# A change to a kernel

A Trainium2 kernel in raw Bass. Each change is traced through the code before it is run; then its result is given, and at the end why.

## The inputs

From the reference program:

~~~python
D_MODEL = 1024
BATCH = 1
SEQ = 256
DEPTH = 2
N_MIXERS = 2
N_GLA_LAYERS = (DEPTH + 1) // 2
N_SB_LAYERS = DEPTH // 2
D_FF = 2816
EPS = 1e-6
GLA_HEADS = 4
GLA_DK = D_MODEL // 2
GLA_DV = D_MODEL
GLA_HK = GLA_DK // GLA_HEADS
GLA_HV = GLA_DV // GLA_HEADS
GLA_GATE_RANK = 16
GLA_GATE_TAU = 16.0
GLA_CHUNK = 64
GLA_IN_COLS = GLA_DK + GLA_DK + GLA_DV + GLA_DV + GLA_GATE_RANK
SB_HEADS = 16
SB_HD = D_MODEL // SB_HEADS
SB_QBLOCK = 128
SB_IN_COLS = 3 * D_MODEL
DEPTH_2 = 1
N_META = 16
NORM_EPS = 1e-6
SSM_WIDTH = D_MODEL // 2
SSM_GROUP = 16
SSM_GROUPS = SSM_WIDTH // SSM_GROUP
SSM_STATE = 64
ML_WIDTH = D_MODEL
ML_HEADS = 4
ML_HEAD_DIM = ML_WIDTH // ML_HEADS
ML_CHUNK = 64
ML_CONV = 4
ML_QKV_BLOCK = 4
PEER_HEADS = 8
PEER_NKEYS = 128
PEER_EXPERTS = PEER_NKEYS * PEER_NKEYS
PEER_TOPK = 16
PEER_QDIM = 256
PEER_HALF = PEER_QDIM // 2
PEER_TOKEN_BLOCK = 256
IN_COLS = SSM_WIDTH + 2 * ML_WIDTH + 2 * D_MODEL
_drawn_inputs = setup_inputs
def setup_inputs(seed=0):
    out = dict(first_inputs(seed))
    for name, value in second_inputs(seed + 1).items():
        if name != "x":
            out[name + "_2"] = value
    return out
def setup_inputs(seed=0):
    import zlib
    import numpy as np
    out = dict(_drawn_inputs(seed))
    spreads = {}
    factors = {'ffn2_norm': 3.636,
     'gla_o_norm': 3.187,
     'ssm_a_re_2': 64.0,
     'ssm_a_im_2': 40.656,
     'ssm_log_dt_2': 42.64,
     'ssm_b_re_2': 51.456,
     'ssm_b_im_2': 51.44,
     'ssm_c_re_2': 53.32,
     'ssm_c_im_2': 53.64,
     'ssm_w_glu_2': 10.582,
     'ssm_b_glu_2': 178.587,
     'ml_conv_b_2': 3.092,
     'ml_norm_g_2': 4.697,
     'norm2_g_2': 5.113,
     'final_norm_g_2': 21.953,
     'ml_skip_2': 3.249}
    for name, (base, spread) in spreads.items():
        noise = np.random.default_rng([zlib.crc32(name.encode()), seed]).standard_normal(out[name].shape)
        drawn = base * np.exp(spread * noise) if base else spread * noise
        out[name] = __import__('jax').numpy.asarray(drawn.astype(out[name].dtype))
    for name, factor in factors.items():
        out[name] = (out[name] * factor).astype(out[name].dtype)
    return out
~~~

## The kernel

This version passes the check below. Parts that the changes do not touch are left out, as marked.

~~~python
from contextlib import ExitStack
import numpy as np
import concourse.bass as bass
from concourse import mybir
F32 = mybir.dt.float32
BF16 = mybir.dt.bfloat16
F32R = mybir.dt.float32r
U32 = mybir.dt.uint32
ACT = mybir.ActivationFunctionType
ALU = mybir.AluOpType
AX_X = mybir.AxisListType.X
P = 128
D = 1024
DC = D // P
SEQ = 256
META = 16
TOK = SEQ + META
DFF = 2816
FT = DFF // P
GLA_H, GLA_K, GLA_V, GLA_RANK, GLA_C = 4, 128, 256, 16, 64
GLA_B = SEQ // GLA_C
# ... lines 22 to 27 stand in the diff
PE_SLOTS = 8
EPS = 1e-6
EXP_AND_LN = "natural_log_exp_and_others"
TWO_PI = 2 * np.pi
ROUND = 12582912.0
RAW = 6
SPLIT = 4
# ... lines 35 to 46 left out
AT, PACKETS = packet_plan()
SMALL = {}
# ... lines 49 to 56 left out
    SMALL[_name] = (_n, _width)
# ... lines 58 to 61 left out
class Counted:
    def __init__(self, sem):
        self.sem, self.n = sem, 0
    def __call__(self, ins):
        self.n += 1
        return ins.then_inc(self.sem, 1)
    def settle(self, eng):
        eng.wait_ge(self.sem, self.n)
# ... lines 70 to 84 left out
def spread(ap, n):
    return ap.unsqueeze(2).to_broadcast([ap.shape[0], ap.shape[1], n])
def bcast(ap, n):
    return ap.unsqueeze(1).to_broadcast([ap.shape[0], n, ap.shape[1]])
def raw_slot(k, n):
    return k.raw[:, n % RAW, :]
def parts_of(k, n):
    return k.split[:, n % SPLIT, 0, :], k.split[:, n % SPLIT, 1, :]
# ... lines 93 to 98 left out
def mm_packet(k, pe, n, out, t0=0, T=SEQ, kc=DC, col=0, width=128):
# ... lines 100 to 104 left out
def refill(k, act, n, i=None):
    m = n + SPLIT
    if i is None:
        if m >= PACKETS:
            return
        act.wait_ge(k.tile_done, n + 1)
        act.wait_ge(k.landed[m % RAW], 16 * (m // RAW + 1))
    else:
        act.wait_ge(k.tile_done, i * BODY + (n + 1))
        act.wait_ge(k.landed[m % RAW], i * (16 * BODY // RAW) + 16 * (m // RAW + 1))
    act.activation(parts_of(k, m)[0], raw_slot(k, m), ACT.Copy).then_inc(k.hi_done, 1)
def split(k, dve, c, src, t0=0, T=SEQ):
    k.dve(dve.tensor_copy(k.xs[:, 0, c, t0:t0 + T], src))
    k.dve.settle(dve)
    return dve.tensor_tensor(k.xs[:, 1, c, t0:t0 + T], src, k.xs[:, 0, c, t0:t0 + T].bitcast(F32), ALU.subtract)
def stage_end(k, eng, who):
    k.stage[who] += 1
    eng.drain().then_inc(k.stage_sem[who], 1)
# ... lines 123 to 132 stand in the diff
        return
    act.wait_ge(k.ss_ready, r + 1)
    act.activation(k.rms[:, 0:T], k.ps[:, 7, 0:T], ACT.Sqrt, bias=k.eps, scale=1.0 / D).then_inc(k.rms_ready, 1)
def norm_pe(k, pe, r, T=SEQ):
    for c in range(DC):
        if c % 4 == 0:
            pe.wait_ge(k.sq_ready, 2 * r + c // 4 + 1)
        last = pe.matmul(k.ps[:, 7, 0:T], k.ones, k.sq[:, c, 0:T], start=(c == 0), stop=(c == DC - 1))
    last.then_inc(k.ss_ready, 1)
def norm_low(k, dve, q, x, gain, T=SEQ, t0=0):
    for c in range(DC):
        g = k.small["gains"][:, gain * DC + c:gain * DC + c + 1]
        dve.wait_ge(k.xh_ready, DC * q + c + 1)
        dve.scalar_tensor_tensor(out=k.xs[:, 1, c, t0:t0 + T], in0=x[:, c, :], scalar=g,
                                 in1=k.xs[:, 0, c, t0:t0 + T].bitcast(F32), op0=ALU.mult, op1=ALU.subtract
                                 ).then_inc(k.xl_ready, 1)
def norm_rstd(k, dve, r, T=SEQ):
# ... lines 150 to 152 left out
def columns_pe(k, pe, q):
# ... lines 154 to 157 left out
    last.then_inc(k.col_ss, 1)
def columns_act(k, act, q):
    act.wait_ge(k.col_ss, q + 1)
    act.activation(k.rcol, k.ps[:, 5:7, 0], ACT.Sqrt, bias=k.eps, scale=1.0 / D).then_inc(k.col_rms, 1)
def columns_dve(k, dve, q, ready=None):
    dve.wait_ge(k.col_rms, q + 1)
# ... lines 164 to 166 left out
    else:
        dve.reciprocal(k.rcol, k.rcol).then_inc(ready, 1)
        dve.wait_ge(ready, 1)
class Tiles:
    def __init__(self, k, engs):
        self.k, self.engs, self.base = k, engs, (k.dve_tiles, k.act_tiles)
# ... lines 173 to 177 left out
    def wait_emptied(self, pe, n):
        if self.engs[n] == "D":
            pe.wait_ge(self.k.dve_emptied, self.base[0] + self.engs[:n + 1].count("D"))
        else:
            pe.wait_ge(self.k.act_emptied, self.base[1] + self.engs[:n + 1].count("A"))
# ... lines 183 to 194 stand in the diff
        k.dve(dve.memset(k.ones, 1.0))
        k.dve(dve.memset(k.one_col, 1.0))
        k.dve(dve.memset(k.neg_ones, -1.0))
        k.dve(dve.memset(k.zero_bf, 0.0))
        k.dve(dve.memset(k.ones_row, 1.0))
    @block.gpsimd
    def _(pool):
        k.pool(pool.memset(k.ident, 1.0))
        k.pool(pool.memset(k.keep_ge, 1.0))
        k.pool(pool.memset(k.keep_gt, 1.0))
        k.pool(pool.memset(k.neg_tri, -1.0))
        k.pool(pool.memset(k.head_row, 1.0))
        k.pool(pool.memset(k.block4, 1.0))
        k.pool(pool.iota(k.iota16, pattern=[[0, 16], [1, 16]], base=0, channel_multiplier=0,
                         allow_small_or_imprecise_dtypes=True))
        k.pool.settle(pool)
        k.pool(pool.affine_select(out=k.ident, in_=k.ident, compare_op=ALU.is_equal, fill=0.0, base=0,
                                  pattern=[[1, P]], channel_multiplier=-1))
        k.pool(pool.affine_select(out=k.keep_ge, in_=k.keep_ge, compare_op=ALU.is_ge, fill=0.0, base=0,
                                  pattern=[[1, P]], channel_multiplier=-1))
        k.pool(pool.affine_select(out=k.keep_gt, in_=k.keep_gt, compare_op=ALU.is_gt, fill=0.0, base=0,
                                  pattern=[[1, P]], channel_multiplier=-1))
        k.pool(pool.affine_select(out=k.neg_tri, in_=k.neg_tri, compare_op=ALU.is_ge, fill=0.0, base=0,
                                  pattern=[[-1, P]], channel_multiplier=1))
        k.pool(pool.affine_select(out=k.head_row, in_=k.head_row, compare_op=ALU.is_equal, fill=0.0, base=0,
                                  pattern=[[1, ML_H], [0, P]], channel_multiplier=-1))
        k.pool(pool.affine_select(out=k.block4, in_=k.block4, compare_op=ALU.is_ge, fill=0.0, base=0,
                                  pattern=[[-4, 32]], channel_multiplier=1))
        k.pool.settle(pool)
        k.pool(pool.affine_select(out=k.block4, in_=k.block4, compare_op=ALU.is_ge, fill=0.0, base=3,
                                  pattern=[[4, 32]], channel_multiplier=-1))
    @block.gpsimd
    def _(pool):
        pool.engine_nop().then_inc(k.consts_made, 1)
    for engine in (block.scalar, block.vector, block.tensor):
        engine(lambda e: e.wait_ge(k.consts_made, 1))
    all_end(k, block)
def all_end(k, block):
    block.scalar(lambda e: stage_end(k, e, "act"))
    block.vector(lambda e: stage_end(k, e, "dve"))
    block.tensor(lambda e: stage_end(k, e, "pe"))
# ... lines 236 to 243 stand in the diff
                sp.wait_ge(k.lo_done, (i - 1) * RAW + (s + 1))
                sp.dma_start(k.raw[:, s, :], wstream[bass.ds(i * RAW + s, 1)].rearrange("a p m -> p (a m)")
                             ).then_inc(k.landed[s], 16)
        for n in range(full * RAW, PACKETS):
            sp.wait_ge(k.lo_done, n - RAW + 1)
            sp.dma_start(k.raw[:, n % RAW, :], wstream[n]).then_inc(k.landed[n % RAW], 16)
def low_parts(k, block, first, last):
    @block.gpsimd
    def _(pool):
        def one(n, i=None):
            pool.wait_ge(k.hi_done, n + 1 if i is None else i * BODY + (n + 1))
            hi, lo = parts_of(k, n)
            pool.tensor_tensor(lo, raw_slot(k, n), hi.bitcast(F32), ALU.subtract).then_inc(k.lo_done, 1)
        turns = (last - first) // BODY
        if turns > 1:
            with pool.Fori(0, turns) as i:
                for j in range(BODY):
# ... lines 261 to 358 stand in the diff
    k.norms += 1
    k.early += 1
    gate_ps, up_ps = [k.ps[:, 4 + b, 0:SEQ] for b in range(2)], [k.ps[:, 6 + b, 0:SEQ] for b in range(2)]
    y = k.ps[:, 0:4, :]
# ... lines 363 to 369 stand in the diff
        refill(k, act, packet)
        one(0, base + 1)
        refill(k, act, packet + 1)
        refill(k, act, packet + 2)
        one(1, base + 2)
        refill(k, act, packet + 3)
        refill(k, act, packet + 4)
        with act.Fori(0, (FT - 2) // 4) as i:
            for j in range(4):
                n = packet + 5 + 3 * j
                refill(k, act, n, i)
                one(j % 2, i * 4 + (base + 3 + j))
                refill(k, act, n + 1, i)
                refill(k, act, n + 2, i)
        refill(k, act, packet + 3 * FT - 1)
    @block.vector
    def _(dve):
        norm_low(k, dve, e, x, gain)
        norm_rstd(k, dve, r)
        def one(b, f, n_gate, n_up, first=False):
            dve.wait_ge(k.tile_done, n_gate)
            if not first:
                dve.wait_ge(k.silu_ready, f - 2)
            dve.tensor_tensor(k.gate_t[:, b, :], gate_ps[b], k.rstd[:, 0:SEQ], ALU.mult).then_inc(k.gate_ready, 1)
            dve.wait_ge(k.tile_done, n_up)
            dve.wait_ge(k.silu_ready, f)
            h, hh, hl = k.gate_s[:, b, :], k.h[:, b, 0, :], k.h[:, b, 1, :]
            dve.tensor_tensor(h, h, up_ps[b], ALU.mult).then_inc(k.h_made, 1)
            dve.wait_ge(k.h_made, f)
            dve.tensor_copy(hh, h).then_inc(k.h_high, 1)
            dve.wait_ge(k.h_high, f)
            dve.tensor_tensor(hl, h, hh.bitcast(F32), ALU.subtract).then_inc(k.h_ready, 1)
        one(0, base + 1, packet + 1, packet + 2, first=True)
        one(1, base + 2, packet + 3, packet + 4, first=True)
        with dve.Fori(0, (FT - 2) // 4) as i:
            for j in range(4):
                n = packet + 5 + 3 * j
                one(j % 2, i * 4 + (base + 3 + j), i * BODY + (n + 1), i * BODY + (n + 2))
        dve.wait_ge(k.h_ready, base + FT)
# ... lines 409 to 425 stand in the diff
            for c in range(DC):
                if first:
                    pe.wait_ge(k.xl_ready, DC * e + c + 1)
                last = matmul3(pe, (gate_ps, up_ps)[w][b], hi[:, c, :], lo[:, c, :],
                               k.xs[:, 0, c, 0:SEQ], k.xs[:, 1, c, 0:SEQ], c == 0, c == DC - 1)
            last.then_inc(k.tile_done, 1)
        def down(b, n, wait, f, stop=False):
            pe.wait_ge(k.h_ready, f)
            pe.wait_ge(k.lo_done, wait)
            hi, lo = parts_of(k, n)
            for c in range(DC):
                last = matmul3(pe, y[:, c // 2, (c % 2) * SEQ:(c % 2 + 1) * SEQ], hi[:, c * P:(c + 1) * P],
                               lo[:, c * P:(c + 1) * P], k.h[:, b, 0, :], k.h[:, b, 1, :], False, stop,
# ... lines 439 to 444 stand in the diff
        pe.wait_ge(k.rms_ready, r + 1)
        half(1, 1, packet + 3, packet + 4)
        down(0, packet + 4, packet + 5, base + 1)
        with pe.Fori(0, (FT - 2) // 4) as i:
            for j in range(4):
                n = packet + 5 + 3 * j
                pe.wait_ge(k.h_ready, i * 4 + (base + 1 + j))
                half(0, j % 2, n, i * BODY + (n + 1))
                half(1, j % 2, n + 1, i * BODY + (n + 2))
# ... lines 454 to 460 stand in the diff
    def _(pe):
        for n in range(8):
            if n == 0:
                pe.wait_ge(ready, count)
            tiles.wait_free(pe, n)
            wait_packet(k, pe, packet + n)
            mm_packet(k, pe, packet + n, k.ps[:, n % 4, 0:SEQ]).then_inc(k.tile_done, 1)
    @block.scalar
    def _(act):
        for n in range(8):
            refill(k, act, packet + n)
    @block.vector
    def _(dve):
        for n in range(8):
# ... lines 475 to 481 stand in the diff
            free()
        wait_packet(k, pe, n0 + j)
        hi, lo = (p.rearrange("p (c m) -> p c m", c=2) for p in parts_of(k, n0 + j))
# ... lines 485 to 489 left out
        last.then_inc(k.tile_done, 1)
def gated_linear_attention(k, block, gain):
    x = k.x[:, :, META:TOK]
    sm, ps = k.small, k.ps
# ... lines 494 to 514 left out
    osq = k.arena.t[:, zb_at:zb_at + 2 * H * SEQ].rearrange("p (h t) -> p h t", h=H)
    rms = take(H, SEQ)
# ... lines 517 to 522 stand in the diff
        columns_act(k, act, cq)
        for n in range(3):
# ... lines 525 to 542 left out
        for n in range(8):
            refill(k, act, p0 + 16 + n)
            act.wait_ge(k.dve_emptied, tiles.base[0] + 13 + n)
# ... lines 546 to 554 left out
    def _(dve):
# ... lines 556 to 573 left out
        rstd = k.rstd[:, 0:SEQ]
        for n in range(4):
            dve.wait_ge(k.tile_done, p0 + n + 1)
            dve.scalar_tensor_tensor(out=qs[:, n, :], in0=ps[:, n % 4, 0:SEQ], scalar=GLA_K ** -0.5, in1=rstd,
                                     op0=ALU.mult, op1=ALU.mult).then_inc(k.dve_emptied, 1)
# ... lines 579 to 638 left out
    def _(pe):
# ... lines 640 to 661 left out
        for half in range(2):
            def free():
                for t in range(2):
                    tiles.wait_free(pe, 8 + 2 * half + t)
# ... lines 666 to 696 left out
        for h in range(H):
            pe.wait_ge(k.gla_sq, h + 1)
            if h == 0:
                for n in range(16, 20):
                    tiles.wait_emptied(pe, n)
# ... lines 702 to 707 left out
    k.arena.at = mark
def stick_breaking(k, block, gain):
# ... lines 710 to 720 left out
    tiles = Tiles(k, ["D"] * 20)
    p0 = AT["sb_in"]
    N3 = 3 * P
    diag = lambda a: a.rearrange("p (j t) -> p j t", j=3)[:, 0:3:2, :]
# ... lines 725 to 734 stand in the diff
                b = ps[:, 4 + h % 2, 0:N3]
                a = ab[:, h % 2, :]
                act.wait_ge(k.sb_z, h + 1)
                if h >= 2:
                    act.wait_ge(k.sb_sp, h - 1)
                k.act(act.activation(a, b, ACT.Abs))
                k.act.settle(act)
                k.act(act.activation(a, a, ACT.Exp, scale=-1.0))
                k.act.settle(act)
                act.activation(a, a, ACT.Ln, bias=k.one_col).then_inc(k.sb_ln, 1)
            if h >= 1:
                g = h - 1
                act.wait_ge(k.sb_log, g + 1)
                if g >= 2:
                    act.wait_ge(k.sb_av, g - 1)
# ... lines 750 to 755 stand in the diff
        rstd = k.rstd[:, 0:SEQ]
        for n in range(16):
            dve.wait_ge(k.tile_done, p0 + n + 1)
            if n < 8:
                i = dve.scalar_tensor_tensor(out=qs[:, n, :], in0=ps[:, n % 4, 0:SEQ], scalar=SB_D ** -0.5, in1=rstd,
                                             op0=ALU.mult, op1=ALU.mult)
# ... lines 762 to 772 stand in the diff
                if h >= 2:
                    dve.wait_ge(k.sb_log, h - 1)
                s = spl[:, h % 2, :]
                k.dve(dve.scalar_tensor_tensor(out=s, in0=ps[:, 4 + h % 2, 0:N3], scalar=0.0, in1=ab[:, h % 2, :],
                                               op0=ALU.max, op1=ALU.add))
# ... lines 778 to 785 left out
            if h >= 2 and (h - 2) % 2 == 1:
                g = h - 2
                dve.wait_ge(k.sb_av, g + 1)
                split(k, dve, g // 2, ps[:, 6 + (g // 2) % 2, 0:SEQ]).then_inc(k.mix_ready, 1)
    @block.tensor
    def _(pe):
        pe.wait_ge(k.xl_ready, DC * (e0 + 1))
        for n in range(16):
            tiles.wait_free(pe, n)
            wait_packet(k, pe, p0 + n)
            mm_packet(k, pe, p0 + n, ps[:, n % 4, 0:SEQ]).then_inc(k.tile_done, 1)
# ... lines 797 to 799 left out
        for half in range(2):
            def free():
                for t in range(2):
                    tiles.wait_free(pe, 16 + 2 * half + t)
            wide_packets(k, pe, p0 + 16 + 4 * half, (2 * half, 2 * half + 1), free)
        tiles.wait_emptied(pe, 19)
        pe.wait_ge(k.col_rms, cq + 1)
        for h in range(SB_H + 2):
# ... lines 808 to 824 left out
            if h >= 2:
                g = h - 2
                pe.wait_ge(k.sb_w, g + 1)
                if g >= 4 and g % 2 == 0:
                    pe.wait_ge(k.mix_ready, k.mixes + g // 2 - 1)
# ... lines 830 to 832 left out
                pe.matmul(b[:, 0:SEQ], v(0), w[:, g % 2, 0:SEQ], start=True, stop=False, skip_group_check=True)
                pe.matmul(b[:, P:SEQ], v(1), w[:, g % 2, SEQ:N3], start=False, stop=True, skip_group_check=True
                          ).then_inc(k.sb_av, 1)
    k.mixes += DC
# ... lines 837 to 842 stand in the diff
    block.scalar(lambda act: norm_act(k, act, r, x, None))
    block.tensor(lambda pe: norm_pe(k, pe, r))
    @block.vector
    def _(dve):
        norm_rstd(k, dve, r)
        for c in range(DC):
            g = k.small["gains"][:, gain * DC + c:gain * DC + c + 1]
            dve.scalar_tensor_tensor(out=x[:, c, :], in0=x[:, c, :], scalar=g, in1=k.rstd[:, 0:SEQ],
                                     op0=ALU.mult, op1=ALU.mult)
    all_end(k, block)
def input_and_states(k, block, gain):
    ps, sm = k.ps, k.small
# ... lines 855 to 862 left out
    bim = sm["b_im"].rearrange("p (j m) -> p j m", j=4)
    cre = sm["c_re"].rearrange("p (c m) -> p c m", c=S5_C)
    cim = sm["c_im"].rearrange("p (c m) -> p c m", c=S5_C)
    ec, es = k.s5_ec, k.s5_es
    p0, pg, po = AT["w_in"], AT["s5_glu"], AT["s5_out"]
    tiles = Tiles(k, ["D"] * 36)
    bank = (0, 1, 2, 7)
# ... lines 870 to 876 stand in the diff
            if n >= 13:
                act.wait_ge(k.dve_emptied, tiles.base[0] + n)
                s = k.sig[:, n - 13, :]
                act.activation(s, s, ACT.Sigmoid)
        act.wait_ge(k.dve_emptied, tiles.base[0] + 36)
        s = k.sig[:, 23, :]
        act.activation(s, s, ACT.Sigmoid).then_inc(k.sig_made, 1)
        for j in range(4):
            act.wait_ge(k.s5_y, j + 1)
            act.activation(y[:, j, :], y[:, j, :], ACT.Gelu_apprx_tanh).then_inc(k.s5_gelu, 1)
        act.preload_act_table(ACT.Sigmoid)
        for j in range(4):
            act.wait_ge(k.tile_done, pg + j // 2 + 1)
            if j % 2 == 0:
                refill(k, act, pg + j // 2)
            act.activation(yg[:, j, :], ps[:, j, 0:SEQ], ACT.Sigmoid, bias=sm["b_glu"][:, j:j + 1]
                           ).then_inc(k.s5_sig, 1)
        for n in range(4):
            refill(k, act, po + n)
# ... lines 896 to 902 stand in the diff
        def empty(n):
            dve.wait_ge(k.tile_done, p0 + n + 1)
            b = ps[:, bank[n % 4], :]
            if n < 12:
                dst = k.u[:, n, :] if n < 4 else k.xm[:, n - 4, 3:3 + TOK]
                dve.tensor_tensor(dst, b[:, 0:TOK], k.rstd, ALU.mult).then_inc(k.dve_emptied, 1)
            else:
                dve.tensor_tensor(k.sig[:, n - 12, :], b[:, 0:SEQ], k.rstd[:, META:TOK], ALU.mult
                                  ).then_inc(k.dve_emptied, 1)
        for n in range(4):
            empty(n)
        for c in range(S5_C):
            b = c % 2
            br, bi = ps[:, 3, 0:TOK], ps[:, 4, 0:TOK]
            dve.wait_ge(k.s5_bu, c + 1)
            if c:
                dve.wait_ge(k.s5_h, c)
# ... lines 920 to 922 left out
            dve.tensor_tensor(t4[:, 3, :], br, es[:, c, :], ALU.mult).then_inc(k.s5_bu_used, 1)
            k.dve.settle(dve)
            dve.wait_ge(k.s5_bu_used, c + 1)
# ... lines 926 to 939 left out
            if c >= 2:
                dve.wait_ge(k.s5_cu, c - 1)
            k.dve(dve.tensor_tensor(hh[:, b, 0, :], t4[:, 0, :], t4[:, 1, :], ALU.subtract))
            k.dve.settle(dve)
            dve.scalar_tensor_tensor(out=hh[:, b, 1, :], in0=t4[:, 2, :], scalar=-1.0, in1=t4[:, 3, :],
                                     op0=ALU.mult, op1=ALU.subtract).then_inc(k.s5_h, 1)
            if c % 4 == 3:
                j = c // 4
                dve.wait_ge(k.s5_cu, c + 1)
                dve.scalar_tensor_tensor(out=y[:, j, :], in0=k.u[:, j, META:TOK], scalar=sm["s5_d"][:, j:j + 1],
                                         in1=y_ps[j], op0=ALU.mult, op1=ALU.add).then_inc(k.s5_y, 1)
        dve.wait_ge(k.s5_h, S5_C)
        convolve(k, dve, 0)
        for j in range(4):
            dve.wait_ge(k.s5_gelu, j + 1)
            split(k, dve, j, y[:, j, :]).then_inc(k.s5_ys, 1)
        for c in range(1, 4):
            convolve(k, dve, c)
        dve.wait_ge(k.tile_done, pg + 2)
        for j in range(4):
            dve.wait_ge(k.s5_sig, j + 1)
# ... lines 961 to 971 left out
    def _(pe):
        def tile(n):
# ... lines 974 to 977 left out
            t0, T = (0, TOK) if n < 12 else (META, SEQ)
# ... lines 979 to 1027 left out
    k.arena.at = mark
# ... lines 1029 to 1044 left out
def mlstm(k, block):
    ps, sm = k.ps, k.small
# ... lines 1047 to 1049 left out
    k.arena.at = k.xc_end
# ... lines 1051 to 1070 left out
    def _(act):
# ... lines 1072 to 1104 left out
    def _(dve):
        for m, name in enumerate(("wq", "wk", "wv")):
            for c in range(DC):
                w4 = sm[name][:, 4 * c:4 * c + 4]
                last = dve.tensor_tensor(bd[:, m, c, :].rearrange("p (n j) -> p n j", j=4), bcast(w4, 32),
# ... lines 1110 to 1185 left out
    def _(pe):
        for n in range(3 * DC):
# ... lines 1188 to 1196 left out
            src = xc[:, c, :] if m < 2 else k.xm[:, c, 3:3 + TOK]
# ... lines 1198 to 1268 left out
    k.arena.at = mark
def mix_out(k, block):
    tiles = Tiles(k, ["D"] * 8)
    packet = AT["ml_out"]
    ps = k.ps
    @block.tensor
    def _(pe):
        for n in range(8):
            tiles.wait_free(pe, n)
            wait_packet(k, pe, packet + n)
            mm_packet(k, pe, packet + n, ps[:, n % 4, 0:SEQ]).then_inc(k.tile_done, 1)
    @block.scalar
    def _(act):
        for n in range(8):
            refill(k, act, packet + n)
    @block.vector
    def _(dve):
        for n in range(8):
            dve.wait_ge(k.tile_done, packet + n + 1)
            g, s = k.sig[:, 16 + n, :], k.sig[:, 8 + n, :]
            dve.tensor_tensor(g, g, ps[:, n % 4, 0:SEQ], ALU.mult).then_inc(k.dve_emptied, 1)
        dve.wait_ge(k.dve_emptied, tiles.base[0] + 8)
        k.dve(dve.tensor_tensor(k.sig[:, 8:16, :], k.sig[:, 8:16, :], k.sig[:, 16:24, :], ALU.add))
        k.dve.settle(dve)
        for c in range(DC):
            split(k, dve, c, k.sig[:, 8 + c, :]).then_inc(k.mix_ready, 1)
    k.mixes += DC
    add_projection(k, block, AT["w_out"], k.mix_ready, k.mixes)
def peer(k, block, gain, ins, out):
    ps, sm = k.ps, k.small
# ... lines 1299 to 1307 left out
    k.sq = take(DC, TOK)
    qT, keys = take(16, SEQ), take(16, PE_N)
    rows = k.arena.t[:, rows_at:rows_at + NS * D].rearrange("p (s m) -> p s m", s=NS)
    k.arena.at = max(k.arena.at, rows_at + NS * D)
# ... lines 1312 to 1329 left out
    tiles = Tiles(k, ["A"] * 16)
    hp = lambda a: a.rearrange("p h k -> p (h k)")
    @block.scalar
    def _(act):
# ... lines 1334 to 1382 left out
    def _(pe):
# ... lines 1384 to 1422 left out
    def _(pool):
        for ph in range(4):
            tab = (ins["u_tab"], ins["v_tab"])[ph % 2]
            with pool.Fori(0, turns // 2) as i:
                for half in range(2):
                    pool.wait_ge(k.px_ids, i * 2 + (turns * ph + half + 1))
                    for s in range(NS):
                        pool.wait_ge(k.px_free, i * (2 * NS) + (NS * (turns * ph + half) + s + 1))
                        pool.sem_inc(k.px_go, 1)
                        pool.indirect_dma_start(rows[:, s, :], None, tab,
                                                bass.IndirectOffsetOnAxis(ap=ids[:, half, s:s + 1], axis=0)
                                                ).then_inc(k.px_in[s], 16)
    @block.vector
    def _(dve):
# ... lines 1437 to 1455 left out
        def choose(t):
# ... lines 1457 to 1472 left out
            for i in range(2):
                for lo in (0, HK // 2):
                    yield lambda i=i, lo=lo: k.dve(dve.tensor_tensor(
# ... lines 1476 to 1479 left out
                for lo in (0, HK // 2):
                    yield lambda i=i, lo=lo: k.dve(dve.tensor_reduce(
# ... lines 1482 to 1484 left out
            for ph in (2 * t, 2 * t + 1):
                yield lambda ph=ph: k.dve(dve.tensor_copy(expert[:, ph * HK:(ph + 1) * HK], sel[:, 0, :]))
# ... lines 1487 to 1502 left out
        for step in choose(0):
# ... lines 1504 to 1523 left out
        def turn(ph, i, half, beside=None, done=0, plain=()):
            t, for_v = ph // 2, ph % 2
            used = lambda n: i * (2 * NS) + (NS * (turns * ph + half + 1) + n)
            steps = beside(i * 2 + half) if beside else ()
# ... lines 1528 to 1532 left out
            for s in range(NS):
# ... lines 1534 to 1543 left out
                if steps:
                    dve.wait_ge(k.px_route, i * (2 * NS) + (done + NS * half + s + 1))
                    dve.sem_inc(k.px_step, 1)
                    steps[s]().then_inc(k.px_route, 1)
# ... lines 1548 to 1562 left out
        def residual(t):
            dve.tensor_tensor(acc[:, t, :], acc[:, t, :], xt[:, t, :], ALU.add).then_inc(k.px_acc, 1)
# ... lines 1565 to 1570 left out
        phase(0, 0, n, beside=sub_key)
# ... lines 1572 to 1574 left out
        steps = list(choose(1))
# ... lines 1576 to 1590 left out
        finish(1)
class Shared:
# ... lines 1593 to 1621 stand in the diff
def build_program(nc, ins, out, upto=99, probe=None):
    with ExitStack() as ctx:
# ... lines 1624 to 1626 left out
        k.arena = Arena(ctx.enter_context(nc.sbuf_tensor("arena", [P, width], F32)), width)
        k.raw = ctx.enter_context(nc.sbuf_tensor("raw", [P, RAW, D], F32))
        k.split = ctx.enter_context(nc.sbuf_tensor("split", [P, SPLIT, 2, D], F32R))
# ... lines 1630 to 1632 left out
        k.zero_bf = ctx.enter_context(nc.sbuf_tensor("zero_bf", [P, 512], BF16))[:, :]
        k.w_gk2 = ctx.enter_context(nc.sbuf_tensor("w_gk2_sb", [GLA_RANK, GLA_H * P], F32))
        k.b_if = ctx.enter_context(nc.sbuf_tensor("b_if_sb", [2 * ML_H, 1], F32))
        k.landed = [ctx.enter_context(nc.semaphore(f"landed{s}")) for s in range(RAW)]
        k.px_in = [ctx.enter_context(nc.semaphore(f"px_in{s}")) for s in range(PE_SLOTS)]
        k.stage_sem = {e: ctx.enter_context(nc.semaphore(f"stage_{e}")) for e in ("pe", "act", "dve")}
        k.stage = {e: 0 for e in k.stage_sem}
# ... lines 1640 to 1645 stand in the diff
        k.small_all = take(SMALL_W)
        k.small = {n: k.small_all[:, a:a + w] for n, (a, w) in SMALL.items()}
        k.rms, k.rstd, k.rcol = take(TOK), take(TOK), take(2)
# ... lines 1649 to 1652 left out
        k.eps, k.one_col = take(1), take(1)
        k.ones_row = take(TOK)
# ... lines 1655 to 1663 stand in the diff
        ]
        low = k.arena.at
        k.sq = take(DC, TOK)
        k.gate_t, k.gate_s = take(2, SEQ), take(2, SEQ)
        shared = k.arena.at
# ... lines 1669 to 1676 stand in the diff
        if upto >= 3:
            feed_forward(k, block, 1, GAIN["ffn2_0"], AT["ffn1"])
        k.arena.at = shared
        k.s5_ec, k.s5_es = take(S5_C, TOK), take(S5_C, TOK)
        tables = k.arena.at
        k.s5_big = [take(S5_C, P) for _ in range(2)]
# ... lines 1683 to 1690 stand in the diff
        top = width - 4 * TOK - DC * (TOK + 3) - 24 * SEQ
        k.arena.at = top
# ... lines 1693 to 1706 left out
        if upto >= 9:
# ... lines 1708 to 1713 stand in the diff
    def columns(w, width=P):
# ... lines 1715 to 1740 left out
    gains = np.concatenate([feat(v) for v in (
# ... lines 1742 to 1756 left out
    small = {
# ... lines 1758 to 1770 left out
    for n, (_, w) in SMALL.items():
# ... lines 1772 to 1781 left out
def kernel(**inputs):
# ... lines 1783 to 1786 left out
    ins = {n: nc.dram_tensor(n, v.shape, mybir.dt.from_np(v.dtype), kind="ExternalInput").ap()
# ... lines 1788 to 1792 left out
~~~

## The check

Each version is built for the chip and then run in the instruction-level simulator with its race detector on. The run must end, and the outputs must be finite and agree with the reference within bounds. A version can fail by a data race, a semaphore race, a deadlock, NaN or inf, wrong values, a read of memory that it has not written, or a refusal by the build. The simulator fills memory that was never written with NaN and refuses most reads of bytes that still belong to an earlier tile.

## Change 1, to the kernel above

~~~diff
--- before.py
+++ after.py
@@ -22,6 +22,9 @@
 SB_H, SB_D = 16, 64
 S5_C = 16
 S5_W = 512
+S5_BESIDE = 2200
+S5_STEP = 190
+S5_ANGLES = 10
 ML_H, ML_D = 4, 256
 PE_H, PE_K, PE_N = 8, 16, 128
 HK = PE_H * PE_K
@@ -123,10 +126,14 @@
     for other, sem in k.stage_sem.items():
         if other != who:
             eng.wait_ge(sem, k.stage[who])
-def norm_act(k, act, r, x, gain, T=SEQ, t0=0):
+def norm_act(k, act, r, x, gain, T=SEQ, t0=0, between=lambda: None):
+    made, k.x_made = k.x_made, [None] * DC
     for c in range(DC if gain is not None else 0):
+        if made[c]:
+            act.wait_ge(*made[c])
         g = k.small["gains"][:, gain * DC + c:gain * DC + c + 1]
         act.activation(k.xs[:, 0, c, t0:t0 + T], x[:, c, :], ACT.Copy, scale=g).then_inc(k.xh_ready, 1)
+    between()
     for h in range(2):
         act.activation(k.sq[:, 4 * h:4 * h + 4, 0:T], x[:, 4 * h:4 * h + 4, :], ACT.Square).then_inc(k.sq_ready, 1)
     if r is None:
@@ -183,12 +190,7 @@
 def setup(k, block):
     @block.scalar
     def _(act):
-        for dst, src in k.small_loads:
-            act.dma_start(dst, src).then_inc(k.small_in, 16)
-        act.wait_ge(k.small_in, 16 * len(k.small_loads))
-        for n in range(SPLIT):
-            act.wait_ge(k.landed[n], 16)
-            act.activation(parts_of(k, n)[0], raw_slot(k, n), ACT.Copy).then_inc(k.hi_done, 1)
+        act.wait_ge(k.x_in, 32)
     @block.vector
     def _(dve):
         k.dve(dve.memset(k.eps, EPS))
@@ -236,8 +238,12 @@
 def weights_in(k, block, wstream):
     @block.sync
     def _(sp):
+        for dst, src in k.first_loads:
+            sp.dma_start(dst, src).then_inc(k.x_in, 16)
         for n in range(RAW):
             sp.dma_start(k.raw[:, n, :], wstream[n]).then_inc(k.landed[n], 16)
+        for dst, src in k.small_loads:
+            sp.dma_start(dst, src).then_inc(k.small_in, 16)
         full = PACKETS // RAW
         with sp.Fori(1, full) as i:
             for s in range(RAW):
@@ -261,98 +267,88 @@
                     one(first + j, i)
         for n in range(first + BODY * turns if turns > 1 else first, last):
             one(n)
-def s5_parameters(k, block):
+def s5_functions(k, act, part):
     sm = k.small
-    t = k.s5_tmp
-    @block.scalar
-    def _(act):
+    if part == 0:
         act.activation(k.s5_dt, sm["log_dt"], ACT.Exp).then_inc(k.s5_act, 1)
+    else:
         act.wait_ge(k.s5_er, 1)
         act.activation(k.s5_r, k.s5_ere, ACT.Exp).then_inc(k.s5_act, 1)
         act.wait_ge(k.s5_th, 1)
         act.activation(k.s5_sin, k.s5_theta, ACT.Sin).then_inc(k.s5_act, 1)
         act.activation(k.s5_half, k.s5_theta, ACT.Sin, scale=0.5).then_inc(k.s5_act, 1)
-    @block.vector
-    def _(dve):
-        def tt(out, a, b, op):
-            k.dve(dve.tensor_tensor(out, a, b, op))
-            k.dve.settle(dve)
-        def ts(out, a, s1, s2, op0, op1):
-            k.dve(dve.tensor_scalar(out, a, s1, s2, op0, op1))
-            k.dve.settle(dve)
+def s5_steps(k, dve):
+    sm = k.small
+    t = k.s5_tmp
+    n16 = S5_C
+    def tt(out, a, b, op, n=n16):
+        return n, lambda: k.dve(dve.tensor_tensor(out, a, b, op))
+    def ts(out, a, s1, s2, op0, op1):
+        return n16, lambda: k.dve(dve.tensor_scalar(out, a, s1, s2, op0, op1))
+    def first():
         dve.wait_ge(k.s5_act, 1)
         dve.tensor_tensor(k.s5_ere, sm["a_re"], k.s5_dt, ALU.mult).then_inc(k.s5_er, 1)
-        tt(k.s5_theta, sm["a_im"], k.s5_dt, ALU.mult)
-        ts(t[0], k.s5_theta, 1.0 / TWO_PI, ROUND, ALU.mult, ALU.add)
-        ts(t[0], t[0], -ROUND, -6.28125, ALU.add, ALU.mult)
-        tt(k.s5_theta, k.s5_theta, t[0], ALU.add)
-        c2 = round((TWO_PI - 6.28125) * 2 ** 23) / 2 ** 23
-        for part in (c2, TWO_PI - 6.28125 - c2):
-            ts(t[1], t[0], part / 6.28125, None, ALU.mult, ALU.bypass)
-            tt(k.s5_theta, k.s5_theta, t[1], ALU.add)
-        dve.tensor_scalar(k.s5_theta, k.s5_theta, 3.1415925, -3.1415925, ALU.min, ALU.max).then_inc(k.s5_th, 1)
+    def sines():
         dve.wait_ge(k.s5_act, 4)
-        tt(t[0], k.s5_half, k.s5_half, ALU.mult)
-        ts(k.s5_cos, t[0], -2.0, 1.0, ALU.mult, ALU.add)
-        tt(t[0], k.s5_r, k.s5_cos, ALU.mult)
-        ts(t[0], t[0], -1.0, None, ALU.add, ALU.bypass)
-        tt(t[1], k.s5_r, k.s5_sin, ALU.mult)
-        tt(t[2], sm["a_re"], sm["a_re"], ALU.mult)
-        tt(t[3], sm["a_im"], sm["a_im"], ALU.mult)
-        tt(t[4], t[2], t[3], ALU.add)
-        k.dve(dve.reciprocal(t[5], t[4]))
-        k.dve.settle(dve)
-        tt(t[2], t[0], sm["a_re"], ALU.mult)
-        tt(t[3], t[1], sm["a_im"], ALU.mult)
-        tt(t[2], t[2], t[3], ALU.add)
-        tt(k.s5_cre, t[2], t[5], ALU.mult)
-        tt(t[2], t[1], sm["a_re"], ALU.mult)
-        tt(t[3], t[0], sm["a_im"], ALU.mult)
-        tt(t[2], t[2], t[3], ALU.subtract)
-        dve.tensor_tensor(k.s5_cim, t[2], t[5], ALU.mult).then_inc(k.s5_coef, 1)
-def s5_tables(k, block):
-    sm = k.small
-    @block.gpsimd
-    def _(pool):
-        t = k.s5_tmp
-        def tt(out, a, b, op):
-            k.pool(pool.tensor_tensor(out, a, b, op))
-            k.pool.settle(pool)
-        pool.wait_ge(k.s5_coef, 1)
-        cre = sm["c_re"].rearrange("p (c m) -> p c m", c=S5_C)
-        cim = sm["c_im"].rearrange("p (c m) -> p c m", c=S5_C)
-        ar, ai = spread(k.s5_cre, 32), spread(k.s5_cim, 32)
-        w = [k.s5_big[i // 2][:, :, 32 * (i % 2):32 * (i % 2) + 32] for i in range(4)]
-        tt(w[0], cre, ar, ALU.mult)
-        tt(w[1], cim, ai, ALU.mult)
-        tt(w[2], cre, ai, ALU.mult)
-        tt(w[3], cim, ar, ALU.mult)
-        tt(cre, w[0], w[1], ALU.subtract)
-        tt(cim, w[2], w[3], ALU.add)
-        ec, es = k.s5_ec, k.s5_es
-        k.pool(pool.memset(ec[:, :, 0:1], 1.0))
-        k.pool(pool.memset(es[:, :, 0:1], 0.0))
-        k.pool.settle(pool)
-        pc, pn = k.s5_cos, k.s5_sin
-        n = 1
-        while n < TOK:
-            m = min(n, TOK - n)
-            bc, bs = spread(pc, m), spread(pn, m)
-            a, b = k.s5_big[0][:, :, 0:m], k.s5_big[1][:, :, 0:m]
-            tt(a, ec[:, :, 0:m], bc, ALU.mult)
-            tt(b, es[:, :, 0:m], bs, ALU.mult)
-            tt(ec[:, :, n:n + m], a, b, ALU.subtract)
-            tt(a, ec[:, :, 0:m], bs, ALU.mult)
-            tt(b, es[:, :, 0:m], bc, ALU.mult)
-            tt(es[:, :, n:n + m], a, b, ALU.add)
-            tt(t[0], pc, pc, ALU.mult)
-            tt(t[1], pn, pn, ALU.mult)
-            tt(t[2], pc, pn, ALU.mult)
-            tt(pc, t[0], t[1], ALU.subtract)
-            k.pool(pool.tensor_tensor(pn, t[2], t[2], ALU.add))
-            k.pool.settle(pool)
-            n *= 2
-        pool.engine_nop().then_inc(k.s5_made, 1)
+        k.dve(dve.tensor_tensor(t[0], k.s5_half, k.s5_half, ALU.mult))
+    yield n16, first
+    yield tt(k.s5_theta, sm["a_im"], k.s5_dt, ALU.mult)
+    yield ts(t[0], k.s5_theta, 1.0 / TWO_PI, ROUND, ALU.mult, ALU.add)
+    yield ts(t[0], t[0], -ROUND, -6.28125, ALU.add, ALU.mult)
+    yield tt(k.s5_theta, k.s5_theta, t[0], ALU.add)
+    c2 = round((TWO_PI - 6.28125) * 2 ** 23) / 2 ** 23
+    for part in (c2, TWO_PI - 6.28125 - c2):
+        yield ts(t[1], t[0], part / 6.28125, None, ALU.mult, ALU.bypass)
+        yield tt(k.s5_theta, k.s5_theta, t[1], ALU.add)
+    yield n16, lambda: dve.tensor_scalar(k.s5_theta, k.s5_theta, 3.1415925, -3.1415925, ALU.min, ALU.max
+                                         ).then_inc(k.s5_th, 1)
+    yield n16, sines
+    yield ts(k.s5_cos, t[0], -2.0, 1.0, ALU.mult, ALU.add)
+    yield tt(t[0], k.s5_r, k.s5_cos, ALU.mult)
+    yield ts(t[0], t[0], -1.0, None, ALU.add, ALU.bypass)
+    yield tt(t[1], k.s5_r, k.s5_sin, ALU.mult)
+    yield tt(t[2], sm["a_re"], sm["a_re"], ALU.mult)
+    yield tt(t[3], sm["a_im"], sm["a_im"], ALU.mult)
+    yield tt(t[4], t[2], t[3], ALU.add)
+    yield n16, lambda: k.dve(dve.reciprocal(t[5], t[4]))
+    yield tt(t[2], t[0], sm["a_re"], ALU.mult)
+    yield tt(t[3], t[1], sm["a_im"], ALU.mult)
+    yield tt(t[2], t[2], t[3], ALU.add)
+    yield tt(k.s5_cre, t[2], t[5], ALU.mult)
+    yield tt(t[2], t[1], sm["a_re"], ALU.mult)
+    yield tt(t[3], t[0], sm["a_im"], ALU.mult)
+    yield tt(t[2], t[2], t[3], ALU.subtract)
+    yield tt(k.s5_cim, t[2], t[5], ALU.mult)
+    cre = sm["c_re"].rearrange("p (c m) -> p c m", c=S5_C)
+    cim = sm["c_im"].rearrange("p (c m) -> p c m", c=S5_C)
+    ar, ai = spread(k.s5_cre, 32), spread(k.s5_cim, 32)
+    w = [k.s5_big[i // 2][:, :, 32 * (i % 2):32 * (i % 2) + 32] for i in range(4)]
+    m = S5_C * 32
+    yield tt(w[0], cre, ar, ALU.mult, m)
+    yield tt(w[1], cim, ai, ALU.mult, m)
+    yield tt(w[2], cre, ai, ALU.mult, m)
+    yield tt(w[3], cim, ar, ALU.mult, m)
+    yield tt(cre, w[0], w[1], ALU.subtract, m)
+    yield tt(cim, w[2], w[3], ALU.add, m)
+    ec, es = k.s5_ec, k.s5_es
+    yield n16, lambda: k.dve(dve.memset(ec[:, :, 0:1], 1.0))
+    yield n16, lambda: k.dve(dve.memset(es[:, :, 0:1], 0.0))
+    pc, pn = k.s5_cos, k.s5_sin
+    n = 1
+    while n < TOK:
+        m = min(n, TOK - n)
+        bc, bs = spread(pc, m), spread(pn, m)
+        a, b = k.s5_big[0][:, :, 0:m], k.s5_big[1][:, :, 0:m]
+        for x, y, z, op in ((bc, bs, ec, ALU.subtract), (bs, bc, es, ALU.add)):
+            yield tt(a, ec[:, :, 0:m], x, ALU.mult, S5_C * m)
+            yield tt(b, es[:, :, 0:m], y, ALU.mult, S5_C * m)
+            yield tt(z[:, :, n:n + m], a, b, op, S5_C * m)
+        yield tt(t[0], pc, pc, ALU.mult)
+        yield tt(t[1], pn, pn, ALU.mult)
+        yield tt(t[2], pc, pn, ALU.mult)
+        yield tt(pc, t[0], t[1], ALU.subtract)
+        yield tt(pn, t[2], t[2], ALU.add)
+        n *= 2
 def feed_forward(k, block, q, gain, packet):
     x = k.x[:, :, META:TOK]
     r, e = k.norms, k.early
@@ -363,7 +359,12 @@
     base = FT * q
     @block.scalar
     def _(act):
-        norm_act(k, act, r, x, gain)
+        def first_parts():
+            if packet == 0:
+                for n in range(SPLIT):
+                    act.wait_ge(k.landed[n], 16)
+                    act.activation(parts_of(k, n)[0], raw_slot(k, n), ACT.Copy).then_inc(k.hi_done, 1)
+        norm_act(k, act, r, x, gain, between=first_parts)
         def one(b, f):
             act.wait_ge(k.gate_ready, f)
             act.activation(k.gate_s[:, b, :], k.gate_t[:, b, :], ACT.Silu).then_inc(k.silu_ready, 1)
@@ -409,17 +410,17 @@
         k.dve(dve.tensor_scalar(k.rstd[:, 0:SEQ], k.rstd[:, 0:SEQ], 0.5, None, ALU.mult))
         k.dve.settle(dve)
         dve.wait_ge(k.tile_done, packet + 3 * FT)
-        for b in range(4):
-            k.dve(dve.tensor_tensor(k.sq[:, 2 * b:2 * b + 2, 0:SEQ], y[:, b, :].rearrange("p (a t) -> p a t", a=2),
-                                    bcast(k.rstd[:, 0:SEQ], 2), ALU.mult))
-        k.dve.settle(dve)
-        for b in range(4):
-            xb = x[:, 2 * b:2 * b + 2, :]
-            dve.tensor_tensor(xb, xb, k.sq[:, 2 * b:2 * b + 2, 0:SEQ], ALU.add)
+        for b in range(5):
+            if b:
+                k.dve.settle(dve)
+            if b < 4:
+                k.dve(dve.tensor_tensor(k.sq[:, 2 * b:2 * b + 2, 0:SEQ], y[:, b, :].rearrange("p (a t) -> p a t", a=2),
+                                        bcast(k.rstd[:, 0:SEQ], 2), ALU.mult))
+            if b:
+                xb = x[:, 2 * b - 2:2 * b, :]
+                dve.tensor_tensor(xb, xb, k.sq[:, 2 * b - 2:2 * b, 0:SEQ], ALU.add).then_inc(k.x_added, 1)
     @block.tensor
     def _(pe):
-        for b in range(4):
-            pe.matmul(y[:, b, :], k.zero_bf[:, 0:P], k.zero_bf, start=True, stop=False, skip_group_check=True)
         def half(w, b, n, wait, first=False):
             pe.wait_ge(k.lo_done, wait)
             hi, lo = (p.rearrange("p (c m) -> p c m", c=DC) for p in parts_of(k, n))
@@ -439,6 +440,8 @@
                                skip_group_check=True)
             last.then_inc(k.tile_done, 1)
         half(0, 0, packet, packet + 1, first=True)
+        for b in range(4):
+            pe.matmul(y[:, b, :], k.zero_bf[:, 0:P], k.zero_bf, start=True, stop=False, skip_group_check=True)
         norm_pe(k, pe, r)
         half(1, 0, packet + 1, packet + 2)
         half(0, 1, packet + 2, packet + 3)
@@ -454,7 +457,7 @@
                 down((1 + j) % 2, n + 2, i * BODY + (n + 3), i * 4 + (base + 2 + j))
         n = packet + 3 * FT - 1
         down((FT - 1) % 2, n, n + 1, base + FT, stop=True)
-    all_end(k, block)
+    k.x_made = [(k.x_added, 4 * q + c // 2 + 1) for c in range(DC)]
 def add_projection(k, block, packet, ready, count):
     tiles = Tiles(k, ["D"] * 8)
     @block.tensor
@@ -475,7 +478,7 @@
             dve.wait_ge(k.tile_done, packet + n + 1)
             xb = k.x[:, n, META:TOK]
             dve.tensor_tensor(xb, k.ps[:, n % 4, 0:SEQ], xb, ALU.add).then_inc(k.dve_emptied, 1)
-    all_end(k, block)
+    k.x_made = [(k.tile_done, packet + 8)] * (DC - 1) + [(k.dve_emptied, tiles.base[0] + 8)]
 def wide_packets(k, pe, n0, banks, free):
     for j in range(4):
         if j == 0:
@@ -517,6 +520,8 @@
     wlr = sm["w_lr"].rearrange("p (c m) -> p c m", c=DC)
     tiles = Tiles(k, ["D"] * 20)
     p0 = AT["gla_in"]
+    for engine in (block.scalar, block.vector, block.tensor):
+        engine(lambda e: e.wait_ge(k.small_in, 16 * len(k.small_loads)))
     @block.scalar
     def _(act):
         norm_act(k, act, r, x, gain)
@@ -725,10 +730,13 @@
     mask = bcast(k.keep_gt, 2)
     @block.scalar
     def _(act):
+        s5_functions(k, act, 0)
         norm_act(k, act, r, x, gain)
         columns_act(k, act, cq)
         for n in range(24):
             refill(k, act, p0 + n)
+            if n == 1:
+                s5_functions(k, act, 1)
         act.preload_act_table_set(EXP_AND_LN)
         for h in range(SB_H + 1):
             if h < SB_H:
@@ -750,6 +758,15 @@
                 act.activation(w[:, g % 2, :], ps[:, 4 + g % 2, 0:N3], ACT.Exp).then_inc(k.sb_exp, 1)
     @block.vector
     def _(dve):
+        steps = list(s5_steps(k, dve))
+        def beside(most):
+            elements = 0
+            while steps and elements < most:
+                cost, step = steps.pop(0)
+                step()
+                k.dve.settle(dve)
+                elements += cost + S5_STEP
+        beside(S5_ANGLES * (S5_C + S5_STEP))
         norm_low(k, dve, e0, x, gain)
         norm_rstd(k, dve, r)
         columns_dve(k, dve, cq)
@@ -762,11 +779,14 @@
             else:
                 i = dve.tensor_tensor(ks[:, n - 8, :], ps[:, n % 4, 0:SEQ], rstd, ALU.mult)
             i.then_inc(k.dve_emptied, 1)
+            beside(S5_BESIDE)
         for half in range(2):
             dve.wait_ge(k.tile_done, p0 + 16 + 4 * (half + 1))
             for t in range(2):
                 dve.tensor_scalar(vt[:, t, half * 512:(half + 1) * 512], ps[:, 2 * half + t, :], k.rcol[:, t:t + 1],
                                   None, ALU.mult).then_inc(k.dve_emptied, 1)
+            beside(3 * S5_BESIDE)
+        beside(10 ** 9)
         for h in range(SB_H + 2):
             if h < SB_H:
                 dve.wait_ge(k.sb_ln, h + 1)
@@ -837,6 +857,7 @@
     add_projection(k, block, AT["sb_out"], k.mix_ready, k.mixes)
     k.arena.at = mark
 def final_of_first(k, block, gain):
+    all_end(k, block)
     x = k.x[:, :, META:TOK]
     r = k.norms
     k.norms += 1
@@ -870,7 +891,6 @@
     y_ps = [ps[:, 5 + j // 2, (j % 2) * SEQ:(j % 2 + 1) * SEQ] for j in range(4)]
     @block.scalar
     def _(act):
-        act.wait_ge(k.s5_made, 1)
         norm_act(k, act, r, k.x, gain, TOK)
         for n in range(36):
             refill(k, act, p0 + n)
@@ -896,7 +916,6 @@
         silu_conv(k, act)
     @block.vector
     def _(dve):
-        dve.wait_ge(k.s5_made, 1)
         k.dve(dve.memset(k.xm[:, :, 0:3], 0.0))
         norm_low(k, dve, e0, k.x, gain, TOK)
         norm_rstd(k, dve, r, TOK)
@@ -1593,29 +1612,29 @@
     pass
 def name_semaphores(k, sem):
     (k.lo_done, k.tile_done, k.hi_done, k.xh_ready, k.sq_ready, k.ss_ready, k.rms_ready,
-     k.xl_ready, k.col_ss, k.col_rms, k.dve_emptied, k.act_emptied, k.small_in, k.consts_made,
-     k.gate_ready, k.silu_ready, k.h_made, k.h_high, k.h_ready, k.mix_ready, k.sig_made,
-     k.rows_in, k.keys_in, k.stored) = (
+     k.xl_ready, k.col_ss, k.col_rms, k.dve_emptied, k.act_emptied, k.x_in, k.consts_made,
+     k.small_in, k.gate_ready, k.silu_ready, k.h_made, k.h_high, k.h_ready, k.x_added,
+     k.mix_ready, k.sig_made, k.rows_in, k.keys_in, k.stored) = (
         sem(n) for n in """lo_done tile_done hi_done xh_ready sq_ready ss_ready rms_ready xl_ready col_ss
-        col_rms dve_emptied act_emptied small_in consts_made gate_ready silu_ready
-        h_made h_high h_ready mix_ready sig_made rows_in keys_in stored""".split())
+        col_rms dve_emptied act_emptied x_in consts_made small_in gate_ready
+        silu_ready h_made h_high h_ready x_added mix_ready sig_made rows_in keys_in
+        stored""".split())
     (k.gla_dve, k.gla_act, k.gla_s, k.gla_silu, k.gla_o, k.gla_sq, k.gla_ss, k.gla_rms,
      k.gla_wlr, k.gla_pe, k.gla_lr, k.gla_qk, k.gla_st, k.gla_copied) = (
         sem(n) for n in """gla_dve gla_act gla_s gla_silu gla_o gla_sq gla_ss gla_rms gla_wlr gla_pe gla_lr
         gla_qk gla_st gla_copied""".split())
     (k.sb_z, k.sb_sp, k.sb_ln, k.sb_log, k.sb_av, k.sb_exp, k.sb_w) = (
         sem(n) for n in """sb_z sb_sp sb_ln sb_log sb_av sb_exp sb_w""".split())
-    (k.s5_act, k.s5_er, k.s5_th, k.s5_h, k.s5_coef, k.s5_made, k.s5_y, k.s5_gelu, k.s5_sig,
-     k.s5_bu, k.s5_bu_used, k.s5_cu, k.s5_ys, k.s5_yg) = (
-        sem(n) for n in """s5_act s5_er s5_th s5_h s5_coef s5_made s5_y s5_gelu s5_sig s5_bu s5_bu_used s5_cu
-        s5_ys s5_yg""".split())
+    (k.s5_act, k.s5_er, k.s5_th, k.s5_h, k.s5_y, k.s5_gelu, k.s5_sig, k.s5_bu, k.s5_bu_used,
+     k.s5_cu, k.s5_ys, k.s5_yg) = (
+        sem(n) for n in """s5_act s5_er s5_th s5_h s5_y s5_gelu s5_sig s5_bu s5_bu_used s5_cu s5_ys s5_yg""".split())
     (k.ml_conv, k.ml_xc, k.ml_qkv, k.ml_gate, k.ml_act, k.ml_gf, k.ml_dve, k.ml_mb, k.ml_den,
      k.ml_exp, k.ml_hz, k.ml_ss, k.ml_s, k.ml_sq, k.ml_rms, k.ml_bd, k.ml_vcopied, k.ml_vt,
      k.ml_vtc, k.ml_cc, k.ml_num, k.ml_sT) = (
         sem(n) for n in """ml_conv ml_xc ml_qkv ml_gate ml_act ml_gf ml_dve ml_mb ml_den ml_exp ml_hz ml_ss
         ml_s ml_sq ml_rms ml_bd ml_vcopied ml_vt ml_vtc ml_cc ml_num ml_sT""".split())
-    (k.pr_s, k.pr_sc, k.pr_rcol, k.pr_t, k.pr_tc, k.pr_gl, k.pr_g, k.pr_ga, k.pr_e) = (
-        sem(n) for n in """pr_s pr_sc pr_rcol pr_t pr_tc pr_gl pr_g pr_ga pr_e""".split())
+    (k.pr_s, k.pr_sc, k.pr_rcol, k.pr_t, k.pr_tc, k.pr_g, k.pr_gl, k.pr_ga, k.pr_e) = (
+        sem(n) for n in """pr_s pr_sc pr_rcol pr_t pr_tc pr_g pr_gl pr_ga pr_e""".split())
     (k.px_dots, k.px_gelu, k.px_acc, k.px_rms, k.px_out, k.px_ids, k.px_free, k.px_go,
      k.px_route, k.px_w, k.px_step) = (
         sem(n) for n in """px_dots px_gelu px_acc px_rms px_out px_ids px_free px_go px_route px_w px_step""".split())
@@ -1640,6 +1659,7 @@
         k.dve = Counted(ctx.enter_context(nc.semaphore("dve_steps")))
         k.act = Counted(ctx.enter_context(nc.semaphore("act_steps")))
         k.pool = Counted(ctx.enter_context(nc.semaphore("pool_steps")))
+        k.x_made = [None] * DC
         k.norms = k.early = k.columns = k.mixes = k.dve_tiles = k.act_tiles = 0
         take = k.arena.take
         k.x = take(DC, TOK)
@@ -1655,9 +1675,10 @@
         k.s5_r, k.s5_sin, k.s5_cos, k.s5_cre, k.s5_cim = (take(S5_C) for _ in range(5))
         k.s5_dt, k.s5_ere, k.s5_theta, k.s5_half = (take(S5_C) for _ in range(4))
         k.s5_tmp = [take(S5_C) for _ in range(6)]
+        g = SMALL["gains"][1]
+        k.first_loads = [(k.x[:, :, META:TOK], ins["xT"]), (k.small_all[:, 0:g], ins["small"][:, 0:g])]
         k.small_loads = [
-            (k.x[:, :, META:TOK], ins["xT"]),
-            (k.small_all, ins["small"]),
+            (k.small_all[:, g:], ins["small"][:, g:]),
             (k.x[:, :, 0:META], ins["metaT"]),
             (k.w_gk2[:, :], ins["w_gk2"]),
             (k.b_if[:, :], ins["b_if"]),
@@ -1669,8 +1690,7 @@
         block = ctx.enter_context(nc.Block())
         weights_in(k, block, ins["wstream"])
         setup(k, block)
-        s5_parameters(k, block)
-        low_parts(k, block, 0, min(AT["sb_out"] + SPLIT, PACKETS))
+        low_parts(k, block, 0, PACKETS)
         feed_forward(k, block, 0, GAIN["ffn1_0"], AT["ffn0"])
         if upto >= 2:
             gated_linear_attention(k, block, GAIN["mix_0"])
@@ -1683,8 +1703,6 @@
         if upto >= 4:
             feed_forward(k, block, 2, GAIN["ffn1_1"], AT["ffn2"])
             stick_breaking(k, block, GAIN["mix_1"])
-            s5_tables(k, block)
-            low_parts(k, block, AT["sb_out"] + SPLIT, PACKETS)
         if upto >= 5:
             feed_forward(k, block, 3, GAIN["ffn2_1"], AT["ffn3"])
             final_of_first(k, block, GAIN["final"])
@@ -1708,6 +1726,7 @@
             k.arena.at = low
             peer(k, block, GAIN["norm2"], ins, out)
         else:
+            all_end(k, block)
             probe(k, block)
 def lay_out(a):
     a = {n: np.asarray(v) for n, v in a.items()}
~~~

### Trace

1. The hunks, in order.
 - New constants `S5_BESIDE`, `S5_STEP`, `S5_ANGLES`.
 - `norm_act` takes per-chunk waits from `k.x_made` and a `between` hook.
 - `setup`: ScalarE waits `k.x_in` 32; the small loads and first splits move.
 - `weights_in`: SP issues `first_loads`, then the weights, then `small_loads`.
 - The S5 parameters and tables become DVE steps plus `s5_functions` on ScalarE; the Pool table code and `s5_made` go.
 - `feed_forward`: first splits inside `norm_act`; the tail adds per pair with `x_added`; zeroing of banks 0-3 moves after the first `half`; `all_end` becomes `k.x_made`.
 - `add_projection`: `all_end` becomes `k.x_made`.
 - GLA: three engines wait `small_in`.
 - `stick_breaking`: interleaved S5 steps.
 - `final_of_first`: gains `all_end`; `input_and_states` drops `s5_made`.
 - Semaphore names, `k.x_made = [None] * DC`, the load lists, one `low_parts` over all packets, and `all_end` before `probe`.

2. Startup. Does the first norm read loaded bytes? `first_loads` holds x and small columns `0:g`, two DMAs of 16 each, so `act.wait_ge(k.x_in, 32)` needs both complete. The Trainium skill's DMA page says only the full count means all data landed, and 32 is the full total here. The gains columns lie in `0:g` if they have offset 0; the layout lines are left out, though `g` is the gains' width. DVE reads the gains after `xh_ready`, which follows that wait. The remaining small columns and x's meta part are covered by `small_in` at GLA on ScalarE, VectorE and TensorE. Closed.

3. First splits. `first_parts` runs only for `packet == 0`, after eight `xh_ready` copies. Pool waits `hi_done` n+1, PE waits `lo_done`. ScalarE's copies need `x_in` and, from `setup`, `consts_made` and the `all_end`, none of which waits for these copies or splits, and the splits need `landed[0..3]` at 16, which SP issues without a wait. No cycle forms.

4. S5 steps at the head of stick breaking. Budget: 10 x (16 + 190) = 2060, each step costs 206, so ten run: `first`, theta, two `ts`, the add, two pairs, and the clamp (1+1+2+1+4+1 = 10). `first` waits `s5_act` 1, given by ScalarE's opening Exp, which waits on nothing of this stage. The clamp raises `s5_th`. ScalarE's part 1 comes after `refill` n=1, which needs `tile_done` p0+2; PE tiles 0 and 1 use free banks. DVE's `sines` waits `s5_act` 4 after emptying tile 0. PE tile 1 does not need DVE to proceed past tile 0. No cycle.

5. S5 results. `k.dve.settle` after every step orders each counted write before the next read; the uncounted `first` and clamp outputs are read by ScalarE behind `s5_er` and `s5_th`. `beside(10 ** 9)` empties the list before the heads. Later consumers sit behind the `all_end` in `final_of_first`. Closed.

6. Tail of `feed_forward`. Trip b=0 multiplies pair 0 into `sq`; b=1 settles, multiplies pair 1, adds pair 0 and raises `x_added`; b=4 settles and adds pair 3. Four increments per call, so call q ends at 4q+4. `x_made[c]` is 4q + c//2 + 1: for q=0, c=0,1 wait 1, c=2,3 wait 2, c=6,7 wait 4. Each chunk is covered by the increment on its own pair. Could ScalarE overwrite `xs` while PE still reads it? The adds follow `tile_done >= packet + 3 * FT`, all PE work. Could Square overwrite `sq` under the adds? ScalarE has waited 4q+4 by then. Closed.

7. Moved bank zeroing. `half(0, 0, ..., first=True)` waits `xl_ready`, which stands behind ScalarE's chunk waits, before banks 0-3 are started with zero. The last previous reader of those banks is DVE's emptying of the projection, and chunk 7 waits for the last `dve_emptied`. `xl_ready` for c=7 precedes the zeroing. Closed.

8. `add_projection` handover. DVE does, for n = 0..7:
`dve.wait_ge(k.tile_done, packet + n + 1)` and
`dve.tensor_tensor(xb, k.ps[:, n % 4, 0:SEQ], xb, ALU.add).then_inc(k.dve_emptied, 1)`, with `xb = k.x[:, n, META:TOK]`.
The next `norm_act` reads `x[:, c, :]` after `act.wait_ge(*made[c])`, and
`k.x_made = [(k.tile_done, packet + 8)] * (DC - 1) + [(k.dve_emptied, tiles.base[0] + 8)]`.
So chunks 0 to 6 wait only for PE's last projection tile. That protects `xs`, which PE reads through tile 7. Does it order the adds into x?

9. Tracing each chunk. Tile n goes to bank n % 4 and is preceded by `tiles.wait_free(pe, n)`. Its body is left out, but four rotating banks require tile n-4 to be emptied. Tile 7 reaching `tile_done` packet+8 thus implies that tile 3 was emptied, so x chunks 0 to 3 are written. For chunk 4, DVE needs `tile_done` packet+5 and raises base+5; PE tile 7 need not observe it. Chunks 5 and 6 raise base+6 and base+7, and tile 7 need not observe those either.

10. Does another edge cover chunks 4 to 6? ScalarE's last projection work is `refill(k, act, packet + 7)`, waiting on `tile_done` and `landed`, both free of DVE's adds. `xh_ready` increments go outward from ScalarE. The `dve_emptied` wait is met at c=7, after the activations on chunks 4, 5 and 6 have been issued. Before the change, `all_end` held every engine here; it is gone. The Trainium skill's overview says the engines run in parallel and synchronise only through semaphores. So ScalarE's read of `x[:, 4..6]` and DVE's in-place write of the same bytes have no order.

11. Reach. This first happens between GLA's projection and `feed_forward` 1, and again between stick breaking and `feed_forward` 3. In time DVE may well have finished chunks 4 and 5 while PE does tile 7, so values could come out right; the missing order remains on every schedule. The later Square reads stand behind chunk 7's wait and are covered.

12. Remaining places. One `low_parts` replaces two with the same per-packet waits. The renamed semaphores appear in matching order in name and string lists. `final_of_first` starts with `all_end` on three engines, so its loopless `norm_act` with gain None is safe.

13. Weighing. The handshake of step 8 leaves chunks 4 to 6 of x unordered between VectorE and ScalarE; the other places close. The race detector is expected to report this at the first projection-to-norm handover, with wrong values only a secondary possibility. The left-out `wait_free` body is the one residual doubt.

Verdict before the run: it fails with a data race (chance of passing: 13 in 100).

### Result

The version failed with a data race.

~~~text
RaceCondition: Single-core race (core 0)
READ(arena) without proper synchronization with prior op WRITE(arena) which is DVE instruction #245, but this READ is only synchronized with DVE instructions through #244.
Prior Instruction I-2328 : DVE TensorTensor wait:S[tile_done]>=95 out=[dt.float32@arena_set+1104:[[32700, 128], [1, 256]]] in=[dt.float32@ps_set:[[4096, 128], [1, 256]], dt.float32@arena_set+1104:[[32700, 128], [1, 256]]] op=AluOpType.add  update:S[dve_emptied]++1
Current Instruction I-2346 : ACT Activation wait:S[tile_done]>=98 out=[dt.float32r@xs_set+1088:[[4352, 128], [1, 256]]] in=[dt.float32@arena_set+1104:[[32700, 128], [1, 256]], 0, dt.float32@arena_set+2196:[[32700, 128], [1, 1]], 0] func=ActivationFunctionType.Copy  update:S[xh_ready]++1
~~~

## Trying a fix

Step 10 found this. Offset 1104 is 4 * 272 + 16, chunk 4 of x: DVE #245 adds it after `tile_done` 95, while ScalarE's Copy reads it after `tile_done` 98. DVE is known only through #244, chunk 3. Every chunk needs a wait on DVE's adds.

~~~diff
--- before.py
+++ after.py
@@ -479,5 +479,5 @@
             xb = k.x[:, n, META:TOK]
             dve.tensor_tensor(xb, k.ps[:, n % 4, 0:SEQ], xb, ALU.add).then_inc(k.dve_emptied, 1)
-    k.x_made = [(k.tile_done, packet + 8)] * (DC - 1) + [(k.dve_emptied, tiles.base[0] + 8)]
+    k.x_made = [(k.dve_emptied, tiles.base[0] + 8)] * DC
 def wide_packets(k, pe, n0, banks, free):
     for j in range(4):
~~~

The count base+8 includes all eight adds, so chunks 4 to 6 are covered at every handover. DVE's last add itself waits for `tile_done` packet + 8, so `xs` remains protected from PE's last reads. DVE needs nothing from the next norm, so no cycle forms. The chief risk is a second fault hidden in the left-out opening of `peer`, which also lost its preceding `all_end`. Chance of passing: 86 in 100.

The patched version passed the check.

The patch cures the fault, and the passing run bears that out; the patched version was not run on a chip. "Every chunk needs a wait on DVE's adds" is too wide: chunks 0 to 3 were already ordered through tile 7. Waiting for `tiles.base[0] + 8` on chunks 0 to 6 adds some order that they do not need, since it holds their copies until the add of chunk 7 is done; chunk 7 already had that wait.

## Why change 1 failed

The Trainium skill's overview decides the case: engines run in parallel and only semaphores order them. A PE count vouches for DVE's work only as far as PE waited for it, directly or through another engine's waits. Before the change, `all_end(k, block)` after the projection made ScalarE wait for VectorE's drain. Without that edge, a chip may read stale or half-added x whenever DVE lags.

The trace in hindsight. Steps 8 to 10 decided it: tile 7 covers chunks 0 to 3, nothing covers 4 to 6. Step 9 rested on the left-out body of `wait_free`; the message's #244 and #245 settle that doubt and the residual one in step 13.

Step 7 is too wide: "The last previous reader of those banks is DVE's emptying of the projection" holds for `feed_forward` 1 and 3. `feed_forward` 2 follows `feed_forward` 1 directly, so the previous reader there is that tail's multiply from `y`, covered by `x_added` 4 * 1 + 4 = 8. The conclusion stands. Step 10's "`all_end` held every engine here" is also too wide: `all_end` joins ScalarE, VectorE and TensorE only, which are the engines that this race concerns.

Step 2's gains offset also rested on left-out lines; the pass of the patched version raises no fault there. The second handover in step 11, before `feed_forward` 3, is cured by the same line. Step 11 does not list a third caller: `mix_out` also ends in `add_projection`, so its `x_made` had the same short counts and is mended by the same line; the reads of x that follow it are left out. The forecast's worry about the opening of `peer` did not show in the run.

To carry over. When a barrier is replaced by per-chunk waits, check for each chunk that the waits imply that its last writer has finished, and that the last readers of what is overwritten have finished too. A matmul count vouches only for evacuations that PE waited for, directly or through another engine's waits, such as those that the reuse of a bank forces.
